# Traces of eight batched 2176 × 2176 matrix products, in bf16

A Trainium2 kernel in Tile, and a series of changes to it. Each change is traced through the code, then its result is given.

The trace of `a @ b` is the sum of the elementwise product of `b` with the transpose of `a`. For each batch `a` is brought as bf16 into `a_six` and `five`, by `gp` except for one row block of the first batch, PE transposes it in 26 tiles through three PSUM slots, and the scalar and vector engines copy the tiles into `at`. `b` is then loaded into `b_six` and into `five`, and for the first seven batches the vector engine multiplies and reduces it against `at` into two columns of `sums`. The last batch of `b` arrives in nine pieces, shared between PE matmuls into `trace_ps` and vector reductions into `late`. Everything stands in one critical section, where hand-written semaphores such as `moved`, `made`, `free`, `product` and `stored` give the order between engines.

## The reference

~~~python
import numpy as np
def setup_inputs():
    B, N = 8, 2176
    return {
        "a": np.random.randn(B, N, N).astype(np.float32),
        "b": np.random.randn(B, N, N).astype(np.float32),
    }
def reference(a, b):
    prod = np.matmul(a, b)
    traces = np.diagonal(prod, axis1=1, axis2=2).sum(axis=-1)
    return traces.astype(np.float32)
import numpy as _np_drawn
_drawn = setup_inputs
def setup_inputs():
    _np_drawn.random.seed(228853995)
    return _drawn()
~~~

## The kernel

This version passes the check below.

~~~python
from contextlib import ExitStack
import concourse.bass as bass
import concourse.tile as tile
from concourse import mybir
from concourse._compat import with_exitstack
class Counted:
    def __init__(self, nc, name):
        self.sem, self.count = nc.alloc_semaphore(name), 0
    def by(self, ins, n=1):
        ins.then_inc(self.sem, n)
        self.count += n
        return self.count
@with_exitstack
def kernel_body(
    ctx: ExitStack,
    tc: tile.TileContext,
    a: bass.AP,
    b: bass.AP,
    out: bass.AP,
):
    nc = tc.nc
    P = 128
    BATCH, N, N2 = a.shape
    assert N == N2 and N % P == 0
    NT = N // P
    SIX, FIVE = 6, 5
    TWICE = 2 * SIX
    assert TWICE + FIVE == NT
    LAST = BATCH - 1
    bf16 = mybir.dt.bfloat16
    f32 = mybir.dt.float32
    MUL, ADD = mybir.AluOpType.mult, mybir.AluOpType.add
    SLOTS = 3
    HALF = 8 * P
    const = ctx.enter_context(tc.tile_pool(name="const", bufs=1))
    big = ctx.enter_context(tc.tile_pool(name="big", bufs=1))
    psum = ctx.enter_context(tc.tile_pool(name="psum", bufs=1, space=bass.MemoryType.PSUM))
    at = big.tile([P, NT, N], bf16, tag="at")
    a_six = big.tile([P, TWICE, N], bf16, tag="a_six")
    b_six = big.tile([P, TWICE, N], bf16, tag="b_six")
    five = big.tile([P, FIVE, N], bf16, tag="five")
    identity32 = const.tile([P, P], f32, tag="identity32")
    identity16 = const.tile([P, P], bf16, tag="identity16")
    ones = const.tile([P, 1], f32, tag="ones")
    sums = const.tile([P, 2 * LAST], f32, tag="sums")
    late = const.tile([P, 8], f32, tag="late")
    diagonal = const.tile([P, P], bf16, tag="diagonal")
    result = const.tile([P, BATCH], f32, tag="result")
    slots = [psum.tile([P, 8, P], f32, tag=f"aT{k}", name=f"aT{k}") for k in range(SLOTS)]
    trace_ps = psum.tile([P, P], f32, tag="trace")
    total = psum.tile([1, 2 * LAST + 1], f32, tag="total")
    groups = [(0, SIX), (SIX * P, SIX), (TWICE * P, FIVE)]
    def tiles_of(rows, start, m):
        words = rows.bitcast(f32)
        dst = at[:, :, start:start + P * m].rearrange("q v (p r) -> q v p r", r=m)
        pairs, singles = [], []
        for first, bm in groups:
            v = first // P
            if bm % 2 == 0:
                for t in range(bm // 2):
                    pairs.append((v + 2 * t, first // 2 + t, bm // 2))
            else:
                singles += [(v + r, first + r, bm) for r in range(bm)]
        for v, c0, step in pairs:
            yield (
                [(f32, r, words[:, r, c0:c0 + step * (P - 1) + 1:step]) for r in range(m)],
                dst[:, v:v + 2, :, :],
                lambda ps: ps[:, 0:m, :].bitcast(bf16).rearrange("q r (p s) -> q s p r", s=2),
            )
        each = 16 // m
        for at0 in range(0, len(singles), each):
            some = singles[at0:at0 + each]
            yield (
                [
                    (bf16, n * m + r, rows[:, r, c0:c0 + step * (P - 1) + 1:step])
                    for n, (_, c0, step) in enumerate(some) for r in range(m)
                ],
                dst[:, some[0][0]:some[0][0] + len(some), :, :],
                lambda ps, k=len(some): ps.bitcast(bf16).rearrange("q a b -> q (a b)")[
                    :, 0:k * m * P
                ].rearrange("q (n r p) -> q n p r", r=m, p=P),
            )
    six_tiles = [
        t for g in range(2)
        for t in tiles_of(a_six[:, g * SIX:(g + 1) * SIX, :], g * SIX * P, SIX)
    ]
    five_tiles = list(tiles_of(five, TWICE * P, FIVE))
    tiles = six_tiles + five_tiles
    EACH, HEAD = len(tiles), len(six_tiles)
    on_vector = [n for n in range(EACH) if n % 4 == 3]
    on_scalar = [n for n in range(EACH) if n % 4 != 3]
    def flat(t):
        return t.rearrange("p r k -> p (r k)")
    def six(src):
        return src[0:TWICE * P, :].rearrange("(g p r) k -> p g (r k)", g=2, r=SIX)
    def rows_of(src, start, m, r0, r1):
        return src[start:start + P * m, :].rearrange("(p r) k -> p (r k)", r=m)[:, r0 * N:r1 * N]
    by_twos = "p (g r) k -> p g (r k)"
    def last_b(v):
        if v < TWICE:
            return b_six[:, v, :]
        return five[:, v - TWICE, :]
    class Piece:
        def __init__(self, v0, v1, lo=0, hi=N):
            self.v0, self.v1, self.lo, self.hi = v0, v1, lo, hi
            t, base = (b_six, 0) if v0 < TWICE else (five, TWICE)
            start, m = next((s, m) for s, m in groups if s <= v0 * P < s + m * P)
            r0, r1 = v0 - start // P, v1 - start // P
            assert r1 <= m and (v1 - v0 == 1 or (lo, hi) == (0, N))
            self.dst = flat(t[:, v0 - base:v1 - base, :])[:, lo:hi + (v1 - v0 - 1) * N]
            src = b[LAST, start:start + P * m, :].rearrange("(p r) k -> p (r k)", r=m)
            self.src = src[:, r0 * N + lo:(r1 - 1) * N + hi]
    pieces = [
        Piece(0, 6), Piece(6, 10), Piece(10, 12), Piece(12, 14), Piece(14, 15), Piece(15, 16),
        Piece(16, 17, 6 * P, N), Piece(16, 17, 2 * P, 6 * P), Piece(16, 17, 0, 2 * P),
    ]
    shares = [
        (0, N, 0), (0, N, 0), (0, 0, 7), (0, 0, 6), (0, N, 0), (HALF, N, 2),
        (6 * P, 11 * P, 0), (0, 0, 0), (0, 0, 0),
    ]
    with tc.tile_critical(no_gpsimd_drain=True):
        def counted(name):
            return Counted(nc, name)
        first_row, first_five = counted("first_row"), counted("first_five")
        d_a6, d_a5, d_b6, d_b5 = (counted(f"load_{x}") for x in ("a6", "a5", "b6", "b5"))
        d_late = [counted(f"late{n}") for n in range(len(pieces))]
        zeros, ready, cast = counted("zeros"), counted("ready"), counted("cast")
        moved, made = nc.alloc_semaphore("moved"), nc.alloc_semaphore("made")
        free = [nc.alloc_semaphore(f"free{k}") for k in range(SLOTS)]
        scalar_done, vector_done = counted("scalar_done"), counted("vector_done")
        product, early, added = counted("product"), counted("early"), counted("added")
        parts, summed, resulted = counted("parts"), counted("summed"), counted("resulted")
        stored, issued = counted("stored"), counted("issued")
        sp = nc.sync
        words = flat(b_six[:, 0:2, :].bitcast(f32))
        first_row.by(sp.dma_start(out=words, in_=rows_of(a[0], 0, SIX, 0, 1)), 16)
        for n in range(BATCH):
            if n == 0:
                sp.wait_ge(cast.sem, 2)
                sp.wait_ge(first_five.sem, 16)
            for load in (d_a6, d_a5):
                sp.wait_ge(load.sem, 16 * (n + 1))
                sp.sem_inc(moved)
        gp = nc.gpsimd
        def fetch(count, dst, src):
            count.by(gp.dma_start(out=dst, in_=src), 16)
        for n in range(BATCH):
            if n == 0:
                fetch(first_five, flat(a_six[:, 1:SIX, :]), rows_of(a[0], 0, SIX, 1, SIX))
                fetch(d_a6, flat(a_six[:, SIX:, :]), rows_of(a[0], SIX * P, SIX, 0, SIX))
                gp.wait_ge(zeros.sem, 2)
                for t in (identity32, identity16):
                    ready.by(gp.affine_select(
                        out=t, in_=t, compare_op=mybir.AluOpType.not_equal, fill=1.0, base=0,
                        pattern=[[-1, P]], channel_multiplier=1,
                    ))
            else:
                gp.wait_ge(made, EACH * (n - 1) + HEAD)
                fetch(d_a6, a_six.rearrange(by_twos, g=2), six(a[n]))
                gp.wait_ge(product.sem, 2 * n)
            fetch(d_a5, flat(five), rows_of(a[n], TWICE * P, FIVE, 0, FIVE))
            if n == 0:
                gp.wait_ge(cast.sem, 2)
            else:
                gp.wait_ge(product.sem, 2 * n - 1)
            if n < LAST:
                fetch(d_b6, b_six.rearrange(by_twos, g=2), six(b[n]))
                gp.wait_ge(made, EACH * (n + 1))
                fetch(d_b5, flat(five), rows_of(b[n], TWICE * P, FIVE, 0, FIVE))
                continue
            for k, piece in enumerate(pieces):
                if piece.v0 == TWICE:
                    gp.wait_ge(made, EACH * (n + 1))
                fetch(d_late[k], piece.dst, piece.src)
        gp.drain()
        pe = nc.tensor
        pe.wait_ge(ready.sem, 3)
        for k in range(SLOTS):
            pe.sem_inc(free[k])
        with pe.Fori(0, BATCH):
            for n, (moves, _, _) in enumerate(tiles):
                if n in (0, HEAD):
                    pe.wait_ge(moved, 1).then_inc(moved, -1)
                ps = slots[n % SLOTS]
                pe.wait_ge(free[n % SLOTS], 1).then_inc(free[n % SLOTS], -1)
                for dtype, place, src in moves:
                    if dtype == f32:
                        last = pe.transpose(ps[:, place, :], src, identity32)
                    else:
                        ps16 = ps.bitcast(bf16).rearrange("q a b -> q (a b)")
                        last = pe.transpose(ps16[:, place * P:(place + 1) * P], src, identity16)
                last.then_inc(made, 1)
        pe.wait_ge(product.sem, 2 * LAST)
        early.by(pe.matmul(total[:, 0:2 * LAST], ones, sums, start=True, stop=True))
        pe.wait_ge(scalar_done.sem, BATCH)
        pe.wait_ge(vector_done.sem, BATCH)
        work = []
        for k, (piece, (lo, hi, more)) in enumerate(zip(pieces, shares)):
            mine = []
            for v in range(piece.v0, piece.v1):
                row = last_b(v)
                for c in range(piece.lo, piece.hi, P):
                    if not lo <= c < hi:
                        mine.append((k, at[:, v, c:c + P], row[:, c:c + P]))
            work += mine
            if more:
                x = at[:, piece.v1 - 1, :]
                work += [(k, x[:, 0:P], x[:, 0:4 * P])] * more
        waited, real = -1, [w for w in work if w[2].shape[-1] == P]
        for w in work:
            k, x, y = w
            if k != waited:
                pe.wait_ge(d_late[k].sem, 16)
                waited = k
            if y.shape[-1] == P:
                ins = pe.matmul(trace_ps, x, y, start=w is real[0], stop=w is real[-1])
            else:
                pe.matmul(slots[0][:, 0:4, :], x, y, start=True, stop=True)
        added.by(ins)
        middle = N // 2
        act = nc.scalar
        act.wait_ge(first_row.sem, 16)
        cast.by(act.copy(out=a_six[:, 0, :middle], in_=words[:, :middle]))
        for n in range(BATCH):
            for t in on_scalar:
                _, dst, view = tiles[t]
                if t == on_scalar[0] and n:
                    act.wait_ge(product.sem, 2 * n)
                act.wait_ge(made, EACH * n + t + 1)
                ins = act.copy(out=dst, in_=view(slots[t % SLOTS]))
                if t != on_scalar[-1]:
                    ins.then_inc(free[t % SLOTS], 1)
                else:
                    scalar_done.by(ins)
        dve = nc.vector
        ready.by(dve.memset(ones, 1.0))
        for t in (identity32, identity16):
            zeros.by(dve.memset(t, 0.0))
        dve.wait_ge(first_row.sem, 16)
        cast.by(dve.tensor_copy(out=a_six[:, 0, middle:], in_=words[:, middle:]))
        def multiply_reduce(x, y, acc, out=None):
            return dve.tensor_tensor_reduce(
                out=x if out is None else out, in0=x, in1=y, scale=1.0, scalar=0.0,
                op0=MUL, op1=ADD, accum_out=acc,
            )
        for n in range(BATCH):
            for t in on_vector:
                _, dst, view = tiles[t]
                if t == on_vector[0] and n:
                    dve.wait_ge(product.sem, 2 * n)
                dve.wait_ge(made, EACH * n + t + 1)
                ins = dve.tensor_copy(out=dst, in_=view(slots[t % SLOTS]))
                if t != on_vector[-1]:
                    ins.then_inc(free[t % SLOTS], 1)
                else:
                    vector_done.by(ins)
            dve.wait_ge(vector_done.sem, n + 1).then_inc(free[on_vector[-1] % SLOTS], 1)
            dve.wait_ge(scalar_done.sem, n + 1).then_inc(free[on_scalar[-1] % SLOTS], 1)
            if n == LAST:
                continue
            for k, (load, t, v0) in enumerate(((d_b6, b_six, 0), (d_b5, five, TWICE))):
                dve.wait_ge(load.sem, 16 * (n + 1))
                product.by(multiply_reduce(
                    flat(at[:, v0:v0 + t.shape[1], :]), flat(t), sums[:, 2 * n + k:2 * n + k + 1],
                ))
        dve.wait_ge(early.sem, 1)
        dve.reduce_sum(
            out=result[:1, 0:LAST],
            in_=total[:, 0:2 * LAST].rearrange("o (b n) -> o b n", n=2),
            axis=mybir.AxisListType.X,
        )
        cols = 0
        for k, (piece, (lo, hi, _)) in enumerate(zip(pieces, shares)):
            if hi > lo:
                dve.wait_ge(d_late[k].sem, 16)
                t, base = (b_six, 0) if piece.v0 < TWICE else (five, TWICE)
                if piece.v1 - piece.v0 > 1:
                    x = flat(at[:, piece.v0:piece.v1, :])
                    y = flat(t[:, piece.v0 - base:piece.v1 - base, :])
                else:
                    x, y = at[:, piece.v0, lo:hi], last_b(piece.v0)[:, lo:hi]
                parts.by(multiply_reduce(x, y, late[:, cols:cols + 1]))
                cols += 1
        dve.wait_ge(added.sem, 1)
        parts.by(multiply_reduce(identity32, trace_ps, late[:, cols:cols + 1], out=diagonal))
        cols += 1
        for c in range(cols):
            pe.wait_ge(parts.sem, c + 1)
            ins = pe.matmul(
                total[:, 2 * LAST:], ones, late[:, c:c + 1], start=c == 0, stop=c == cols - 1,
            )
        summed.by(ins)
        dve.wait_ge(summed.sem, 1)
        resulted.by(dve.tensor_copy(out=result[:1, LAST:], in_=total[:, 2 * LAST:]))
        sp.wait_ge(resulted.sem, 1)
        stored.by(sp.dma_start(
            out=out.rearrange("(a b) -> a b", a=1), in_=result[:1, :],
        ), 16)
        sp.wait_ge(stored.sem, 16)
_INS = ['a', 'b']
_OUTS = [((8,), 'float32')]
def kernel(**inputs):
    import numpy as _np
    import concourse.bacc as _bacc
    import concourse.tile as _tile
    from concourse import mybir as _mybir
    from concourse.bass_utils import run_bass_kernel_spmd as _run
    nc = _bacc.Bacc("TRN2", target_bir_lowering=False, num_devices=1)
    arrays, args = {}, []
    for name in _INS:
        a = _np.ascontiguousarray(inputs[name])
        if a.dtype.kind in "iu":
            a = a.astype(_np.int64)
        arrays[f"in_{name}_dram"] = a
        args.append(nc.dram_tensor(f"in_{name}_dram", a.shape, _mybir.dt.from_np(a.dtype), kind="ExternalInput").ap())
    for i, (shape, dtype) in enumerate(_OUTS):
        dt = _mybir.dt.from_np(_np.dtype(dtype))
        args.append(nc.dram_tensor(f"out_{i}_dram", shape, dt, kind="ExternalOutput").ap())
    with _tile.TileContext(nc) as tc:
        kernel_body(tc, *args)
    r = _run(nc, [arrays], core_ids=[0])
    got = tuple(r.results[0][f"out_{i}_dram"] for i in range(len(_OUTS)))
    return got[0]
~~~

## The check

Each version is built for the chip and then run in the instruction-level simulator with its race detector on. The run must end, and the outputs must be finite and agree with the reference within bounds. A version can fail by a data race (a PSUM bank conflict among them), a semaphore race, a deadlock, NaN or inf, wrong values, a read of memory that it has not written, or a refusal by the build. The simulator fills memory that was never written with NaN and refuses most reads of bytes that still belong to an earlier tile. Tile gives a tile its slot at its first write; tiles of one tag take their slots in the order in which the code first writes them, while other ready work may be reordered; a deadlock over slots is found when the kernel is built.

## Change 1, to the kernel above

This one passes the check and is taken as given; a later change starts from it.

~~~diff
--- before.py
+++ after.py
@@ -101,8 +101,8 @@
             return b_six[:, v, :]
         return five[:, v - TWICE, :]
     class Piece:
-        def __init__(self, v0, v1, lo=0, hi=N):
-            self.v0, self.v1, self.lo, self.hi = v0, v1, lo, hi
+        def __init__(self, v0, v1, lo=0, hi=N, parts=((0, P),)):
+            self.v0, self.v1, self.lo, self.hi, self.parts = v0, v1, lo, hi, parts
             t, base = (b_six, 0) if v0 < TWICE else (five, TWICE)
             start, m = next((s, m) for s, m in groups if s <= v0 * P < s + m * P)
             r0, r1 = v0 - start // P, v1 - start // P
~~~

## Change 2, on top of change 1

~~~diff
--- before.py
+++ after.py
@@ -85,8 +85,9 @@
         for t in tiles_of(a_six[:, g * SIX:(g + 1) * SIX, :], g * SIX * P, SIX)
     ]
     five_tiles = list(tiles_of(five, TWICE * P, FIVE))
-    tiles = six_tiles + five_tiles
-    EACH, HEAD = len(tiles), len(six_tiles)
+    tiles = five_tiles + six_tiles
+    EACH, HEAD = len(tiles), len(five_tiles)
+    SECOND = HEAD + len(six_tiles) // 2
     on_vector = [n for n in range(EACH) if n % 4 == 3]
     on_scalar = [n for n in range(EACH) if n % 4 != 3]
     def flat(t):
@@ -296,7 +297,7 @@
         stored.by(sp.dma_start(
             out=out.rearrange("(a b) -> a b", a=1), in_=result[:1, :],
         ), 16)
-        sp.wait_ge(stored.sem, 16)
+    gp.wait_ge(stored.sem, 16)
 _INS = ['a', 'b']
 _OUTS = [((8,), 'float32')]
 def kernel(**inputs):
~~~

The change puts `five_tiles` ahead of `six_tiles`, redefines `HEAD`, adds `SECOND`, and moves the closing wait on `stored.sem` to `gp` after the critical section. Two things are to be checked: whether each `moved` increment PE consumes follows the load its next tiles read, and whether all transposes reading `a_six` are finished when `made` reaches `EACH * (n - 1) + HEAD` and `gp` refills it.

`sp` still walks `for load in (d_a6, d_a5)`, so a batch's first `moved` follows the load of `a_six`. PE spends it at tile 0, which now transposes `five`. The pairing is reversed, and `five` can be read before its load lands.

`five_tiles` holds 8 tiles and `six_tiles` 18, so `HEAD` is 8. At batch 1 `gp` asks only for `made` at 8 before it refills `a_six`, but in batch 0 it has already waited for 26, with all 18 of its tiles counted. That is no race.

The race on `five` is not reached, because of `gp.wait_ge(stored.sem, 16)`. It stands outside the critical section and touches no tile, so no dependency holds it behind the block. It likely takes Pool's queue ahead of the block. Pool issues no `affine_select`, `ready` stays at 1 from the `memset` of `ones`, and PE stops at `pe.wait_ge(ready.sem, 3)`. `made` stays 0, `resulted` is never raised, `sp` never issues the store, and `stored` stays 0. Scheduling is done on leaving `with _tile.TileContext(nc) as tc:`.

Verdict: it deadlocks.

Result: the version deadlocked.

~~~text
DeadlockException: Deadlock detected!
  line 320, in kernel: with _tile.TileContext(nc) as tc:
~~~

## Change 3, to the kernel above

~~~diff
--- before.py
+++ after.py
@@ -258,7 +258,7 @@
             dve.wait_ge(scalar_done.sem, n + 1).then_inc(free[on_scalar[-1] % SLOTS], 1)
             if n == LAST:
                 continue
-            for k, (load, t, v0) in enumerate(((d_b6, b_six, 0), (d_b5, five, TWICE))):
+            for k, (load, t, v0) in enumerate(((d_b5, five, TWICE), (d_b6, b_six, 0))):
                 dve.wait_ge(load.sem, 16 * (n + 1))
                 product.by(multiply_reduce(
                     flat(at[:, v0:v0 + t.shape[1], :]), flat(t), sums[:, 2 * n + k:2 * n + k + 1],
~~~

The change makes the vector engine reduce `five` before `b_six` in each batch but the last, which also swaps their columns in `sums`. Two things are to be checked: whether each `gp` wait on `product.sem` covers the reduction that reads the buffer `gp` then refills, and whether the final `reduce_sum` still adds both columns of a batch into that batch's entry of `result`.

In each batch n below `LAST` the vector engine raises `product` twice, now first for `five` and then for `b_six`. For n ≥ 1 `gp` waits for `product` ≥ 2n before it loads `a[n]` into `five`, and 2n counts both reductions of every earlier batch. The later wait for 2n - 1, before `b_six` is refilled, would alone cover only `five`. It follows the wait for 2n in the same Pool stream, and `product` never falls, so the reduction of `b_six` is also counted before its refill.

The new order does not block either. The load behind `d_b5` needs `made` at 26(n + 1), and by then no increment of `product` from batch n is asked for.

Column 2n of `sums` now holds the part from `five` and column 2n + 1 the part from `b_six`. PE waits for `product` ≥ 14 and sums each of the 14 columns apart into `total`. `reduce_sum` views them as `"o (b n) -> o b n"` with n = 2, so the swap only exchanges two addends of one entry.

Verdict: it passes the check.

Result: the version passed the check.

## Change 4, to the kernel above

~~~diff
--- before.py
+++ after.py
@@ -296,7 +296,9 @@
         stored.by(sp.dma_start(
             out=out.rearrange("(a b) -> a b", a=1), in_=result[:1, :],
         ), 16)
-        sp.wait_ge(stored.sem, 16)
+    landed = nc.alloc_registers('landed', engines=[mybir.EngineType.Pool])
+    nc.regs_mov(landed, 16)
+    gp.wait_ge(stored.sem, landed)
 _INS = ['a', 'b']
 _OUTS = [((8,), 'float32')]
 def kernel(**inputs):
~~~

The change moves the closing wait on `stored.sem` from `sp` inside the critical section to `gp` after it, with the threshold held in the register `landed`. Two things are to be checked: whether `landed` holds 16 on the Pool engine when the wait reads it, and whether `stored.sem` remains valid and ordered after the store to `out` once the `tile_critical` block has closed.

`landed` is allocated for the Pool engine alone, and `nc.regs_mov(landed, 16)` stands directly before the wait that reads it. The store raises `stored` by 16, so threshold and increment agree.

`stored` comes from `nc.alloc_semaphore`, and no printed line releases it at the end of the block. Order is another matter. The critical section is one unit for scheduling, and dependencies come from tile accesses. The wait touches no tile, so no edge ties it behind the block; it is ready at once and heads Pool's queue.

Pool then issues neither `fetch(first_five, ...)` nor the two `affine_select`s. `ready` has 1 of 3 from the `memset` of `ones`, so PE stops at `pe.wait_ge(ready.sem, 3)`. `made` stays 0, the scalar engine waits for 1 and the vector engine for 4. `cast` does reach 2, but `sp` then stops at `sp.wait_ge(first_five.sem, 16)`, far ahead of the store in its own stream. `stored` therefore stays 0, and the wait on Pool holds back the very work that would raise it.

Verdict: it deadlocks.

Result: the version deadlocked.

~~~text
DeadlockException: Deadlock detected!
simulate(): machine quiescent with 23 timeline(s) still parked — deadlock:
  core 0 I-1046: parked on SemWait { wait: SyncWait { sync_type: semaphore, id: 131, ant_name: Some("stored"), wait_mode: sem_ge_reg, wait_value: None, wait_reg: Some("Pool_landed") }, receive_overhead_ns: 8 }
  core 0 I-196: parked on SemWait { wait: SyncWait { sync_type: semaphore, id: 116, ant_name: Some("ready"), wait_mode: sem_ge_imm, wait_value: Some(3), wait_reg: None }, receive_overhead_ns: 12 }
  core 0 I-537: parked on SemWait { wait: SyncWait { sync_type: semaphore, id: 119, ant_name: Some("made"), wait_mode: sem_ge_imm, wait_value: Some(1), wait_reg: None }, receive_overhead_ns: 8 }
[cut]
~~~
